# A change to a kernel

A Trainium2 kernel in raw Bass. Each change is traced through the code before it is run; then its result is given, and at the end why.

## The inputs

From the reference program:

~~~python
D_MODEL = 1024
BATCH = 1
SEQ = 256
DEPTH = 2
DEC_BATCH = 8
DEC_SEQ = 8
PAST_LEN = 2048
PAGE_SIZE = 128
N_A_LAYERS = DEPTH // 2
N_B_LAYERS = DEPTH - N_A_LAYERS
SSM_EXPAND = 2
D_INNER = SSM_EXPAND * D_MODEL
SSM_HEAD_DIM = 64
SSM_HEADS = D_INNER // SSM_HEAD_DIM
SSM_GROUPS = 8
SSM_HEADS_PER_GROUP = SSM_HEADS // SSM_GROUPS
D_STATE = 128
CONV_W = 4
CONV_DIM = D_INNER + 2 * SSM_GROUPS * D_STATE
IN_PROJ_DIM = D_INNER + CONV_DIM + SSM_HEADS
SSD_CHUNK = 128
HEAD_DIM = 64
DIL_PATTERNS = ((128, 1), (512, 4), (2048, 16))
N_DIL = len(DIL_PATTERNS)
HEADS_PER_BRANCH = D_MODEL // (2 * HEAD_DIM)
KV_PER_BRANCH = 2
Q_PER_KV = HEADS_PER_BRANCH // KV_PER_BRANCH
N_Q_HEADS = N_DIL * HEADS_PER_BRANCH
N_KV_HEADS = N_DIL * KV_PER_BRANCH
ATTN_OUT_DIM = HEADS_PER_BRANCH * HEAD_DIM
WIN_MAX = max(w for w, _ in DIL_PATTERNS)
WIN_BUF = min(WIN_MAX, PAST_LEN)
ROPE_DIM = HEAD_DIM // 4
ROPE_THETA = 500000.0
Q_BLOCK = 128
PEER_HEADS = 8
PEER_N_KEYS = 128
~~~

The reference program's inputs, by name, type and shape:

~~~text
x_prompt: float32 [1, 256, 1024]
x_sample: float32 [8, 8, 1024]
state_conv: float32 [1, 8, 3, 4096]
state_ssm: float32 [1, 8, 32, 64, 128]
cache_k: float32 [8, 2048, 6, 64]
cache_v: float32 [8, 2048, 6, 64]
p_prompt: float32 [2, 1, 256, 256]
p_sample: float32 [2, 8, 8, 256]
norm_mix: float32 [2, 1024]
norm_ffn: float32 [2, 1024]
norm_ple: float32 [2, 1024]
ssm_w_in: float32 [1, 1024, 6176]
ssm_conv_w: float32 [1, 4, 4096]
ssm_conv_b: float32 [1, 4096]
ssm_dt_bias: float32 [1, 32]
ssm_a_log: float32 [1, 32]
ssm_d: float32 [1, 32]
ssm_norm: float32 [1, 2048]
ssm_w_out: float32 [1, 2048, 1024]
kv_norm: float32 [1024]
w_kv: float32 [1024, 768]
k_norm: float32 [64]
w_q: float32 [1, 1024, 1536]
q_norm: float32 [1, 64]
w_o: float32 [1, 512, 1024]
peer_w_query: float32 [2, 1024, 2048]
peer_sub_keys: float32 [2, 2, 128, 128]
peer_u: float32 [2, 16384, 1024]
peer_v: float32 [2, 16384, 1024]
ple_w_proj: float32 [2, 256, 1024]
ple_w_gate: float32 [2, 1024, 1024]
~~~

## The kernel

This version passes the check below. Parts that the changes do not touch are left out, as marked.

~~~python
import numpy as np
import concourse.bass as bass
import concourse.mybir as mybir
from concourse.alu_op_type import AluOpType as ALU
from contextlib import ExitStack
ACT = mybir.ActivationFunctionType
AX = mybir.AxisListType
F32 = mybir.dt.float32
U32 = mybir.dt.uint32
I32 = mybir.dt.int32
D = 1024
KD = D // 128
NTOK = 320
ROWS = (128, 128, 64)
OFF = (0, 128, 256)
GROUP_TILES = {"P": (0, 1), "S": (2,)}
ALL = (0, 1, 2)
# ... lines 18 to 23 left out
PLE = 256
EPS = 1e-6
# ... lines 26 to 80 left out
        self.sem, self.n, self.counts = sem, 0, counts
# ... lines 82 to 86 left out
    def at(self, key):
        return self.sem, self.counts[key]
# ... lines 89 to 94 left out
def build(nc, I, O, counts):
# ... lines 96 to 98 left out
    with ctx:
        sb = lambda name, shape, dt=F32: ctx.enter_context(nc.sbuf_tensor(name, shape, dt))
# ... lines 101 to 110 left out
        uT = sb("uT", [128, 16, NTOK])
        wring = sb("wring", [128, NW, 2048])
        gain = sb("gain", [128, 2, D])
        small = sb("small", [128, 1280])
        arena = sb("arena", [128, ARENA])
        banks = ctx.enter_context(nc.psum_tensor("banks", [128, NB, 512], F32))
# ... lines 117 to 131 left out
        def claim(pe, key):
            b = turn[0] % ring[0]
            turn[0] += 1
            bank_uses[b] += 1
            jobs[key] = b, bank_uses[b]
            if bank_uses[b] > 1:
                pe.wait_ge(bank_free[b].sem, bank_uses[b] - 1)
            return banks[:, b, :]
        def full(key):
            return bank_full[jobs[key][0]].sem, 1
# ... lines 142 to 144 left out
        def filled(eng, key):
            eng.wait_ge(*full_at(key))
            return banks[:, jobs.get(key, (0, 1))[0], :]
        def free(key):
            return bank_free[jobs.get(key, (0, 1))[0]].sem, 1
        def freed(key):
            b, n = jobs.get(key, (0, 1))
            return bank_free[b].sem, n
# ... lines 153 to 159 left out
        def plan_weight(key, matrix, row0, col0, cols, rows=512):
# ... lines 161 to 244 left out
        BLOCKS = (128, 128, 64)
# ... lines 246 to 262 left out
        for ph in range(7):
# ... lines 264 to 284 left out
        pT = area(10304, 2, 128)
        p_rows = area(10560, PLE)
        sgate = area(10816, 512)
        gate_w = area(0, 8, D)
        proj_w = area(8192, 2, D)
# ... lines 290 to 322 left out
        rows_buf = area(SEL + 5888, PSLOTS, D)
        assert SEL + 5888 + PSLOTS * D <= ARENA
# ... lines 325 to 336 left out
        stt2 = small[:, 1112:1136]
# ... lines 338 to 348 left out
            return key_halves[p % 2][b2][:, b, :]
        vnew = gain[:, :, :].rearrange("p s d -> p (s d)")[:, 0:1536].rearrange("p (c n) -> p c n", c=4)
        masks = uT[:, 8:16, :].rearrange("p k t -> p (k t)")
        pmask = (masks[:, 768:1152], masks[:, 0:768])
        smask = masks[:, 768:768 + SCOLS]
        qvar, qrstd, qtmp = (small[:, 104 + 90 * i:194 + 90 * i].rearrange("p (t h) -> p t h", t=3) for i in range(3))
        so = small[:, 680:808]
# ... lines 356 to 361 stand in the diff
        h_in = [signal(f"h_loaded{t}") for t in range(3)]
        gain_in = [signal(f"gain_loaded{i}") for i in range(2)]
        cst_in = signal("constants_loaded")
        rows_in = signal("conv_rows_loaded")
        dtw_in = signal("dt_weights_loaded")
        vec_in = signal("head_vectors_loaded")
        h0_in = [signal(f"state_loaded{i}") for i in range(3)]
# ... lines 369 to 374 left out
        prow_in = signal("ple_rows_loaded")
# ... lines 376 to 382 left out
        sums_closed = signal("expert_sums_closed")
        vnew_in = signal("new_values_moved")
        stored = signal("outputs_stored")
        last_ple_in = signal("last_ple_weights_loaded")
        act_order, dve_order, pool_order = signal("scalar_step"), signal("vector_step"), signal("pool_step")
        act_done, dve_done, pool_done = signal("scalar_result"), signal("vector_result"), signal("pool_result")
        def stepper(eng, order):
            def s(ins, sig=None, key=None):
                sig = sig or order
                ins.then_inc(*sig.mark(key))
                eng.wait_ge(sig.sem, sig.n)
            def freeing(ins, key):
                ins.then_inc(*free(key))
                eng.wait_ge(*freed(key))
# ... lines 397 to 420 left out
        def _(pe):
            def transposes(key, pieces):
                bank = claim(pe, key)
                for col, src in pieces:
                    r, c = src.shape[0], src.shape[-1]
                    mm = pe.transpose(bank[0:c, col:col + r], src, ident[0:r, 0:r])
                mm.then_inc(*full(key))
# ... lines 428 to 434 left out
            def norm_taken(key, tiles=ALL):
                for t in tiles:
                    for half in range(2):
                        pe.wait_ge(*freed(("uT", key, t, half)))
            def norm_transposes(key, tiles=ALL):
                norm_turns(key, tiles)
                norm_taken(key, tiles)
            def project_block(key, n, kchunks, tiles=ALL):
                acc = {t: claim(pe, (key, n, t)) for t in tiles}
                for half in range(kchunks // 4):
                    w = weight(pe, (key, n, half), (key, n, tiles[-1]))
                    for t in tiles:
# ... lines 447 to 450 left out
                        if kk == kchunks - 1:
                            mm.then_inc(*full((key, n, t)))
# ... lines 453 to 458 left out
            for t in range(3):
# ... lines 460 to 463 left out
                mm.then_inc(*full(("dt", t)))
# ... lines 465 to 478 left out
            for n in range(8):
                w = [weight(pe, ("xbc", n, half), ("xbc", 4 * n + 3)) for half in range(2)]
                for j in range(4):
# ... lines 482 to 485 left out
                    mm.then_inc(*full(("xbc", 4 * n + j)))
# ... lines 487 to 498 left out
            def sample_states(g):
                x = step_of(2, g) % 2
                pe.wait_ge(*pool_done.at(("ctm", g)))
                for i in range(2):
                    for q in range(2):
                        pe.wait_ge(*freed(("h0T", 2 * g + i, q)))
# ... lines 505 to 509 left out
                mm.then_inc(*full(("inter", 2, g)))
                pe.wait_ge(*dve_done.at(("bm", g)))
                for i in range(2):
                    for q in range(2):
# ... lines 514 to 516 left out
                        mm.then_inc(*full(("hupd", 2 * g + i, q)))
            def scan_front(t, g):
# ... lines 519 to 524 left out
                mm.then_inc(*full(("seg", t, g)))
                bank = claim(pe, ("cb", t, g))
                pe.matmul(bank[0:R, 0:R], bcT[:, g, tok], bcT[:, 8 + g, tok], start=True, stop=True)\
                  .then_inc(*full(("cb", t, g)))
            def final_state(g):
                pe.wait_ge(*freed(("state", 1, g)))
                transposes(("hfin", g), [(i * 128, hT[:, g, i * 128:(i + 1) * 128]) for i in range(2)])
            def scan_back(t, g):
                R, x = ROWS[t], step_of(t, g) % 2
                if t == 1:
                    pe.wait_ge(*freed(("state", 0, g)))
                    bank = claim(pe, ("inter", t, g))
                    pe.matmul(bank[:, 0:256], bcT[:, 8 + g, OFF[t]:OFF[t] + R], hT[:, g, :], start=True, stop=True)\
                      .then_inc(*full(("inter", t, g)))
# ... lines 539 to 544 left out
                mm.then_inc(*full(("y", t, g)))
                if t == 2:
                    sample_states(g)
                if t < 2:
                    bank = claim(pe, ("state", t, g))
                    pe.matmul(bank[:, 0:256], btok[:, t, g * 128:(g + 1) * 128], xdtt[:, x, :], start=True, stop=True)\
                      .then_inc(*full(("state", t, g)))
# ... lines 552 to 561 left out
            def scores(l, t, quads):
                for q in quads:
# ... lines 564 to 574 left out
                    mm.then_inc(*full(("score", l, t, q)))
            def first_queries(n):
                w = [weight(pe, ("query0", n, half), ("q", 4 * n + 3)) for half in range(2)]
                for j in range(4):
# ... lines 579 to 582 left out
                    mm.then_inc(*full(("q", 4 * n + j)))
            def first_scores(q):
                for b in range(4 * q, 4 * q + 4):
                    pe.wait_ge(*freed(("q", b)))
                scores(0, 0, [q])
            def after_sample_turn(g):
                if g == 0:
                    turn_sub_keys(0)
                    for t in range(2):
                        for q in range(4):
                            pe.wait_ge(*freed(("yT", t, q)))
                if g < 2:
                    project_block("out", g, 16, (0, 1))
                if g == 2:
                    pe.wait_ge(*freed(("sk", 0)))
# ... lines 598 to 602 left out
            for q in range(6):
                for t in range(3):
                    pe.wait_ge(*freed(("tok", q, t)))
            pe.wait_ge(*dve_done.at("da"))
            pe.wait_ge(*dve_done.at(("silu", CONV_BLKS - 1)))
            for t in range(3):
# ... lines 609 to 612 left out
                pe.matmul(bank[0:R, 64:96], ones[0:R, 0:R], da[0:R, t, :], start=True, stop=True)\
                  .then_inc(*full(("cum", t)))
            bank = claim(pe, "ec")
            for hd in range(HEADS):
                rows, k = slice(64 * (hd % 2), 64 * (hd % 2) + 64), hd // 2
                mm = pe.matmul(bank[rows, k * 8:(k + 1) * 8], da[0:64, 2, hd:hd + 1].to_broadcast([64, 64]),
                               cst[0:64, C_BM:C_BM + 8], start=True, stop=True)
            mm.then_inc(*full("ec"))
# ... lines 621 to 651 left out
            def query(t, b):
# ... lines 653 to 658 left out
                mm.then_inc(*full(("q1", t, b)))
            def ask_rows():
                for i in range(19):
                    if i < 8:
                        project_half("query12", ASK_ORDER[i // 2], i % 2, 2)
                    if i in (3, 5, 7, 9):
                        m = (i - 3) // 2
                        pe.wait_ge(*freed(("query12", ASK_ORDER[m], 2)))
                        transposes(("q1", 2, m), [(j * 128, q_rows[0:64, m % 3, j * 128:(j + 1) * 128]) for j in range(4)])
                    if i in (7, 11):
                        for m in range((i - 3) // 2):
                            pe.wait_ge(*freed(("q1", 2, m)))
                        scores(1, 2, [(i - 7) // 4])
                    yield
            def ask(t):
# ... lines 674 to 677 left out
                for i in range(27 if t < 2 else 0):
                    if i < 16:
                        query(t, i)
                    if t == 0 and i == 4:
                        pe.wait_ge(*freed(("sk", 1)))
                    if i in (5, 9, 13, 17):
                        for b in range(i - 5, i - 1):
                            pe.wait_ge(*freed(("q1", t, b)))
# ... lines 686 to 695 left out
            def project_half(key, n, half, t, kchunks=KD):
# ... lines 697 to 707 left out
                if kk == kchunks - 1:
                    mm.then_inc(*full((key, n, t)))
            def embed(l, t):
                R = ROWS[t]
                pe.wait_ge(*prow_in.at((l, t)))
# ... lines 713 to 715 left out
                pe.wait_ge(*freed(("pT", l, t)))
                if (l, t) == (1, 0):
                    pe.wait_ge(*last_ple_in.at("all"))
                for n in range(2):
# ... lines 720 to 723 left out
                    mm.then_inc(*full((f"pproj{l}", n, t)))
# ... lines 725 to 730 left out
            def prompt_scores(t, hd):
                r, j = divmod(hd, 4)
                rows, K = slice(64 * r, 64 * r + 64), 128 * (t + 1)
                per = 3 if t == 0 else 2
                for c in range(t + 1):
# ... lines 736 to 739 left out
                    mm.then_inc(*full(("s", t, hd, c)))
            def prompt_turn(t, hd):
                x, n = hd % 2, 3 * (t + 1)
                pe.wait_ge(*act_done.at(("p", t, hd)))
# ... lines 744 to 746 left out
            def prompt_values(t, hd):
                r, x, n = hd // 4, hd % 2, 3 * (t + 1)
                for c in range(t + 1):
                    pe.wait_ge(*freed(("pt", t, hd, c)))
# ... lines 751 to 755 left out
                mm.then_inc(*full(("o", t, hd)))
            def prompt_attention(t):
# ... lines 758 to 773 left out
                pe.wait_ge(*freed(("oT", t)))
# ... lines 775 to 779 left out
            def sample_scores(p):
                for c in range(7):
                    pe.wait_ge(*freed(("kc", p, c)))
                for c in range(4):
                    bank = claim(pe, ("ss", p, c))
                    for b2 in range(2):
                        rows, q = slice(64 * b2, 64 * b2 + 64), qst[:, :, 2 * p + b2, :]
# ... lines 787 to 793 left out
                    mm.then_inc(*full(("ss", p, c)))
            def sample_turn(p):
                pe.wait_ge(*act_done.at(("sp", p)))
# ... lines 797 to 801 left out
            def sample_values(p):
                for c in range(4):
                    pe.wait_ge(*freed(("spt", p, c)))
# ... lines 805 to 808 left out
                for b2 in range(2):
                    rows = slice(64 * b2, 64 * b2 + 64)
# ... lines 811 to 815 left out
                mm.then_inc(*full(("so", p)))
# ... lines 817 to 842 left out
            def chain(t):
# ... lines 844 to 868 left out
                for g in range(4):
                    pe.wait_ge(*freed(("qk", t, g)))
# ... lines 871 to 884 left out
            def combine(n, at):
                l, t = UNITS[n]
                if at == 0 and n > 0:
                    pe.wait_ge(*dve_done.at(("h", "peer") + UNITS[n - 1]))
                if at % BATCH == 0:
                    pe.wait_ge(*act_done.at(("placed", n, at // BATCH)))
# ... lines 891 to 903 left out
                else:
                    for half in range(2):
                        mm = pe.matmul(sum_banks[0][64 * half:64 * half + 64, :], ident[0:64, 0:64],
                                       h[0:64, 2, half * 512:(half + 1) * 512], start=False, stop=True, skip_group_check=True)
                mm.then_inc(*sums_closed.mark((l, t)))
            def late():
                for q in range(4):
                    pe.wait_ge(*freed(("yT", 2, q)))
# ... lines 912 to 918 left out
                for i in range(8):
                    for b in (2 * i, 2 * i + 1):
                        w = [weight(pe, ("queryS", b // 4, half), ("qS", b | 3)) for half in range(2)]
                        bank = claim(pe, ("qS", b))
                        for k in range(KD):
                            mm = pe.matmul(bank[:, 0:64], w[k // 4][:, k % 4, (b % 4) * 128:(b % 4 + 1) * 128],
                                           uT[:, k, 256:320], start=(k == 0), stop=(k == KD - 1))
                        mm.then_inc(*full(("qS", b)))
                    yield
                yield
                for b in range(16):
                    pe.wait_ge(*freed(("qS", b)))
# ... lines 931 to 938 left out
            def beside(ph):
                if ph == 0:
                    yield from both(late(), first_select())
                elif ph == 1:
                    yield from second_select
                    yield from select(0, 2)
                elif ph < 5:
# ... lines 946 to 951 stand in the diff
            ring[0] = 4
# ... lines 953 to 958 stand in the diff
                advance(side)
                if ph < 6:
# ... lines 961 to 982 stand in the diff
                if last is not None:
                    sp.wait_ge(*u_ready.at(last))
                sp.dma_start(gain[:, i, :], row.to_broadcast([128, D])).then_inc(*gain_in[i].mark(name, 16))
            for t in range(3):
                src = I["x_prompt"][0, OFF[t]:OFF[t] + 128, :] if t < 2 else I["x_sample"].rearrange("b s d -> (b s) d")
                sp.dma_start(h[0:ROWS[t], t, :], src).then_inc(*h_in[t].mark("x", 16))
            load_gain(0, "mix0", I["norm_mix"][0:1, :])
# ... lines 990 to 996 left out
            sp.wait_ge(*dve_done.at("small"))
            sp.dma_start(small[:, 1136:1184], I["angles"]).then_inc(angles_in.sem, 16)
# ... lines 999 to 1004 left out
            for q in range(8):
                sp.wait_ge(*freed(("newst", q)))
                cols = slice(q * 512, (q + 1) * 512)
                sp.dma_start(O["prompt_conv"][0, 0, :, cols], newst[0:3, q, :]).then_inc(*newst_out.mark(by=16))
                sp.dma_start(O["sample_conv"][0, :, :, cols].rearrange("b w c -> (b w) c"), newst[3:27, q, :])\
                  .then_inc(*newst_out.mark("all", 16))
            load_weights(sp, load_index[("out", 1, 0)])
            def store_state(blk):
                sp.wait_ge(*dve_done.at(("hnew", blk)))
                sp.dma_start(O["sample_ssm"][0, :, 2 * blk:2 * blk + 2, :, :].rearrange("b h p n -> (h p) b n"),
                             hnew[:, blk % 2, :, :]).then_inc(*hnew_out[blk % 2].mark(blk, 16))
            for t in range(3):
                for half in range(2):
                    sp.wait_ge(*full_at(("uT", "mix0", t, half)))
# ... lines 1019 to 1024 left out
            def store_final(g):
                sp.wait_ge(*freed(("hfin", g)))
                sp.dma_start(O["prompt_ssm"][0, 0, 4 * g:4 * g + 4, :, :].rearrange("(i h) p n -> (h p) i n", i=2),
# ... lines 1028 to 1035 left out
                store_final(g)
            for g in range(8):
                for blk in (2 * g, 2 * g + 1):
                    if blk + 3 < 16:
                        load_state(blk + 3)
                    store_state(blk)
                if g < 6:
# ... lines 1043 to 1050 stand in the diff
            load_weights(sp, load_index[("queryS", 0, 0)])
            for n in range(2):
                sp.wait_ge(*full_at(("outS", n, 2)))
            sp.dma_start(masks[:, 0:768], I["masks"][:, 384:1152]).then_inc(*masks_in.mark("P", 16))
            sp.dma_start(masks[:, 768:1152], I["masks"][:, 0:384]).then_inc(*masks_in.mark("P", 16))
            def load_ple_rows(l, t, last=None):
                src = I["p_prompt"][l, 0, OFF[t]:OFF[t] + 128, :] if t < 2 else I["p_sample"][l].rearrange("b s d -> (b s) d")
                if last is not None:
                    sp.wait_ge(*full_at(("pT",) + last))
                sp.dma_start(p_rows[0:ROWS[t], :], src).then_inc(*prow_in.mark((l, t), 16))
            def store_heads(t):
                sp.wait_ge(*dve_done.at(("rope", t)))
                for name, src in (("k", qkn[:, NQH:, :].rearrange("p h d -> p (h d)")), ("v", kvs[:, t, 384:768])):
                    dst = O["prompt_" + name][0, OFF[t]:OFF[t] + 128] if t < 2 else O["sample_" + name].rearrange("b s h d -> (b s) h d")
                    sp.dma_start(dst.rearrange("t h d -> t (h d)"), src[0:ROWS[t], :]).then_inc(*stored.mark(("heads", t), 16))
            def load_cache(p, w, halves=(0, 1)):
                name, ready = ("cache_k", "cache_v")[w], (keys_in[p % 2], values_in)[w]
                for b2 in halves:
                    rows = I[name][2 * p + b2]
                    dst = key_halves[p % 2][b2] if w == 0 else cache[:, 1, 13 * b2:13 * b2 + 13, :]
                    last = key_block(p, 13 * b2 + 12) if w == 0 else dst[:, 12, :]
                    cut = lambda r, g: r[:, :, 2 * g:2 * g + 2, :].rearrange("b m h d -> m b (h d)")
                    sp.dma_start(dst[:, 0:4, :], cut(rows[PAST - 512:, :, :].rearrange("(b m) h d -> b m h d", m=128), 1))\
                      .then_inc(*ready.mark(by=16))
                    sp.dma_start(dst[:, 4:12, :], cut(rows.rearrange("(m b) h d -> b m h d", b=16)[0:8], 2))\
                      .then_inc(*ready.mark(by=16))
                    sp.dma_start(last, rows[PAST - 128:, 0:2, :].rearrange("m h d -> m (h d)")).then_inc(*ready.mark(p, by=16))
            kv_norm = I["kv_norm"].rearrange("(a d) -> a d", a=1)
            ffn_user = ("ffn0", 2)
            for t in range(3):
# ... lines 1081 to 1084 left out
                load_gain(PLE_SLOT, f"ple0{t}", I["norm_ple"][0:1, :], ("mix1", t - 1) if t else None)
# ... lines 1086 to 1118 left out
            load_gain(PLE_SLOT, "ple10", I["norm_ple"][1:2, :])
            load_ple_rows(1, 0, (0, 2))
            sp.wait_ge(*full_at(("score", 1, 2, 1)))
            sp.dma_start(proj_w, I["ple_w_proj"][1].rearrange("(k p) n -> p k n", p=128)).then_inc(*last_ple_in.mark(by=16))
            for half in range(2):
                sp.dma_start(gate_w[:, 4 * half:4 * half + 4, :],
                             I["ple_w_gate"][1, half * 512:(half + 1) * 512, :].rearrange("(k p) n -> p k n", p=128))\
                  .then_inc(*last_ple_in.mark("all", 16))
            for t in range(3):
                gain_in[PLE_SLOT].counts[f"ple1{t}"] = gain_in[PLE_SLOT].n
                if t:
# ... lines 1130 to 1136 stand in the diff
        @block.scalar
        def _(act):
            s, freeing = stepper(act, act_order)
            def square(key, t, ready):
                act.wait_ge(*ready)
                s(act.activation(u[0:ROWS[t], t, :], h[0:ROWS[t], t, :], ACT.Square,
                                 accum_out=ssq[0:ROWS[t], t:t + 1]), squares, (key, t))
            def take_turned(key, t):
                for half in range(2):
                    bank = filled(act, ("uT", key, t, half))
                    freeing(act.activation(uT[:, 4 * half:4 * half + 4, OFF[t]:OFF[t] + ROWS[t]],
                                           bank.rearrange("p (j r) -> p j r", j=4)[:, :, 0:ROWS[t]], ACT.Copy),
                            ("uT", key, t, half))
            def norm(key, ready, tiles=ALL):
                act.wait_ge(*dve_done.at("small"))
                for t in tiles:
                    square(key, t, ready(t))
                for t in tiles:
                    take_turned(key, t)
            norm("mix0", lambda t: h_in[t].at("x"))
            act.wait_ge(vec_in.sem, 48)
            s(act.activation(a_bc, a_bc, ACT.Exp), act_done, "a")
            act.wait_ge(*dve_done.at("dt_abs"))
            s(act.activation(dtmp, dtmp, ACT.Exp, scale=-1.0))
            s(act.activation(dtmp2, dtmp, ACT.Ln, bias=1.0), act_done, "dt_ln")
            for n in range(4):
                for t in range(3):
                    bank = filled(act, ("z", n, t))
                    s(act.activation(z[0:ROWS[t], t, n * 512:(n + 1) * 512], bank[0:ROWS[t], :], ACT.Tanh, scale=0.5),
                      act_done, ("ztanh", n, t))
                if n == 0:
                    for half in range(2):
                        bank = filled(act, ("rows", half))
                        freeing(act.activation(stT[:, 16 * half:16 * half + 16, :],
                                               bank[:, 0:464].rearrange("p (j r) -> p j r", j=16), ACT.Copy), ("rows", half))
                    bank = filled(act, "ng")
                    freeing(act.activation(ngT, bank[:, 0:16], ACT.Copy), "ng")
            def conv_tanh(b):
                act.wait_ge(*dve_done.at(("conv", b)))
                s(act.activation(sg[:, b % 3, :], cacc[:, b % 3, :], ACT.Tanh, scale=0.5), act_done, ("ctanh", b))
            def take_tokens(n):
                for t in range(3):
                    bank = filled(act, ("tok", n, t))
                    dst = xs[t][0:ROWS[t], n * 512:(n + 1) * 512] if n < 4 else btok[0:ROWS[t], t, (n - 4) * 512:(n - 3) * 512]
# ... lines 1181 to 1235 left out
            for n in range(3 * GROUPS):
# ... lines 1237 to 1258 left out
                s(act.activation(yt[0:R, x, :], z[0:R, t, g * 256:(g + 1) * 256], ACT.Square,
                                 accum_out=gvar[0:R, t, g:g + 1]), act_done, ("gsq", t, g))
# ... lines 1261 to 1318 left out
            def embed(l, t):
# ... lines 1320 to 1329 left out
                def gate_tanh(n):
                    bank = filled(act, (f"pgate{l}{t}", n, t))
                    if n == 1:
                        act.wait_ge(*dve_done.at(("ple", l, 0, t)))
# ... lines 1334 to 1409 left out
            def chain(t):
# ... lines 1411 to 1435 left out
                for g in range(4):
                    bank = filled(act, ("qk", t, g)).rearrange("p (j r) -> p j r", j=4)
                    if g == 3:
                        dst = kT[:, :, OFF[t]:OFF[t] + R] if t < 2 else kTs
# ... lines 1440 to 1442 left out
                    else:
                        if g == 0:
                            act.wait_ge(*dve_done.at("qst_zero"))
                        for r in range(2):
                            rows = slice(64 * r, 64 * r + 64)
                            dst = qst[rows, g, :, 32 * r:32 * r + 32].rearrange("p b (j i) -> p b j i", j=4)
# ... lines 1449 to 1465 left out
            def take_coefficients(n):
# ... lines 1467 to 1470 left out
                else:
                    s(act.activation(coefT[0:64, 0:64], bank[0:m, 0:64], ACT.Copy))
                    freeing(act.activation(coefT[64:128, 0:64], bank[0:m, 64:128], ACT.Copy), ("coefT", l, t))
            def place_batch(n, batch):
# ... lines 1475 to 1478 left out
                elif n > 0:
                    act.wait_ge(*sums_closed.at(UNITS[n - 1]))
                else:
                    act.wait_ge(*dve_done.at("place_zero"))
                s(act.activation(place_spots(t, batch), batch_tokens(t, batch), ACT.Copy), act_done, ("placed", n, batch))
            def late():
# ... lines 1485 to 1487 left out
                for i in range(9):
                    for b in (2 * i - 2, 2 * i - 1):
                        if b >= 0:
                            bank = filled(act, ("qS", b))
                            freeing(act.activation(qTS[:, b, :], bank[:, 0:64], ACT.Copy), ("qS", b))
# ... lines 1493 to 1507 left out
                elif ph < 5:
                    yield from chain(ph - 2)
                else:
                    yield from embed(1, ph - 5)
            for ph in range(7):
                side = beside(ph)
# ... lines 1514 to 1519 stand in the diff
                advance(side)
                if ph < 6:
# ... lines 1522 to 1535 stand in the diff
            def tell(key):
                s(dve.tensor_copy(small[:, 1200:1201], cst[:, 0:1]), dve_done, key)
            def rsqrt(r, v, tmp):
                s(dve.tensor_scalar(tmp.bitcast(U32), v.bitcast(U32), 1, None, ALU.logical_shift_right))
                s(dve.tensor_scalar(r.bitcast(I32), tmp.bitcast(I32), -1.0, float(0x5F3759DF), ALU.mult, ALU.add))
                for _ in range(3):
                    s(dve.tensor_tensor(tmp, r, r, ALU.mult))
                    s(dve.tensor_tensor(tmp, tmp, v, ALU.mult))
                    s(dve.tensor_scalar(tmp, tmp, -0.5, 1.5, ALU.mult, ALU.add))
                    s(dve.tensor_tensor(r, r, tmp, ALU.mult))
            def norm(key, i, tiles=ALL, name=None, fresh=True):
                c = slice(tiles[0], tiles[-1] + 1)
                if fresh:
                    dve.wait_ge(*squares.at((key, tiles[-1])))
                    s(dve.tensor_scalar(var[:, c], ssq[:, c], 1.0 / D, EPS, ALU.mult, ALU.add))
                    rsqrt(rstd[:, c], var[:, c], nwt[:, c])
                dve.wait_ge(*gain_in[i].at(name or key))
                for t in tiles:
                    R = ROWS[t]
                    s(dve.scalar_tensor_tensor(u[0:R, t, :], h[0:R, t, :], rstd[0:R, t:t + 1], gain[0:R, i, :],
                                               ALU.mult, ALU.mult), u_ready, (key, t))
            s(dve.memset(small[:, :], 0.0), dve_done, "small")
            norm("mix0", 0)
# ... lines 1559 to 1563 left out
            dve.wait_ge(*act_done.at("dt_ln"))
# ... lines 1565 to 1573 left out
            for n in range(4):
                for t in range(3):
                    zz = z[0:ROWS[t], t, n * 512:(n + 1) * 512]
                    dve.wait_ge(*act_done.at(("ztanh", n, t)))
# ... lines 1578 to 1580 left out
            def conv(b):
                dve.wait_ge(*freed(("xbc", b)))
                if b >= 3:
                    dve.wait_ge(*act_done.at(("ctanh", b - 3)))
# ... lines 1585 to 1594 left out
            def silu(b):
                dve.wait_ge(*act_done.at(("ctanh", b)))
# ... lines 1597 to 1601 left out
                dst = xc[:, b % 8, :] if b < 16 else bcT[:, b - 16, :]
# ... lines 1603 to 1618 left out
            def mix(n):
# ... lines 1620 to 1623 left out
                dve.wait_ge(*freed(("seg", t, g)))
                d = dec[0:R, x, 0:4 * R].rearrange("p (j r) -> p j r", j=4)
                s(dve.tensor_tensor(d, d, repeat(cbm[0:R, x, 0:R], 4), ALU.mult), dve_done, ("m", t, g))
            def scale_rows(t):
                R = ROWS[t]
                dve.wait_ge(*act_done.at(("gsq", t, GROUPS - 1)))
# ... lines 1630 to 1641 left out
            def add_to_h(key, l, t, n):
                hh = h[0:ROWS[t], t, n * 512:(n + 1) * 512]
# ... lines 1644 to 1666 left out
            def pick_quad(l, t, q):
                x, n = (3 * l + t) % 2, 2 * TOPK
                ks = slice(n * q, n * q + n)
                dve.wait_ge(*freed(("score", l, t, q)))
# ... lines 1671 to 1712 left out
            for n in range(3 * GROUPS):
# ... lines 1714 to 1737 left out
                if n >= 2:
                    dve.wait_ge(*act_done.at(("gsq", (n - 2) // 8, (n - 2) % 8)))
# ... lines 1740 to 1776 left out
            def finish_select(l, t):
# ... lines 1778 to 1780 left out
                dve.wait_ge(*act_done.at(("gate_exp", l, t)))
# ... lines 1782 to 1799 left out
            def dot(n, at):
                (l, t), (k, use) = UNITS[n], turn_of["u", n, at]
                dve.wait_ge(gathered[k].sem, 16 * (use + 1))
                dve.scalar_tensor_tensor(rows_buf[:, k, :], rows_buf[:, k, :], 1.0, u_now, ALU.mult, ALU.mult,
                                         accum_out=pact[:, n % 2, at:at + 1]).then_inc(slot_free[k].sem, 1)
            def gelu(n):
# ... lines 1806 to 1815 left out
                dve.wait_ge(*act_done.at(("gelu_tanh", l, t)))
# ... lines 1817 to 1822 left out
            def take_peer(l, t):
                dve.wait_ge(*sums_closed.at((l, t)))
# ... lines 1825 to 1838 left out
            def embed(l, t):
# ... lines 1840 to 1842 left out
                for n in range(2):
                    for _ in range(3 if n == 0 else 2):
                        yield
                    dve.wait_ge(*freed((f"pgate{l}{t}", n, t)))
# ... lines 1847 to 1849 left out
                    hh = h[0:R, t, n * 512:(n + 1) * 512]
                    s(dve.tensor_tensor(hh, hh, gt, ALU.add), dve_done, ("ple", l, n, t))
                yield
            def normalise_heads(t):
# ... lines 1854 to 1858 left out
                if t > 0:
                    dve.wait_ge(*stored.at(("heads", t - 1)))
                for g in range(3):
                    src = q_raw[0:R, g * 512:(g + 1) * 512].rearrange("p (r j d) -> p r j d", r=2, j=4)
                    dst = qkn[0:R, 8 * g:8 * g + 8, :].rearrange("p (j r) d -> p r j d", r=2)
# ... lines 1864 to 1895 left out
            def prompt_out(t, hd):
                x = hd % 2
                dve.wait_ge(*act_done.at(("p", t, hd)))
# ... lines 1899 to 1915 left out
            def sample_max(p):
                if p == 0:
                    dve.wait_ge(*masks_in.at("S"))
                    dve.wait_ge(*stored.at(("heads", 2)))
# ... lines 1920 to 1927 left out
            def sample_out(p):
                dve.wait_ge(*act_done.at(("sp", p)))
# ... lines 1930 to 1935 left out
            def sample_back(p):
                bank = filled(dve, ("soT", p))[:, 0:128].rearrange("p (b r c f i) -> p b r c f i", b=2, r=2, c=2, f=2)
                for r in range(2):
                    for f in range(2):
                        for c in range(2):
                            src = bank[64 * r:64 * r + 64, :, r, c, f, :]
                            dst = uT[64 * f:64 * f + 64, 2 * r + c, 256 + 16 * p:272 + 16 * p].rearrange("p (b i) -> p b i", b=2)
# ... lines 1943 to 1964 left out
            def chain(t):
# ... lines 1966 to 1968 left out
                dve.wait_ge(*full_at(("uT", "kv", t, 1)))
# ... lines 1970 to 1975 left out
                dve.wait_ge(*act_done.at(("qsq", t)))
                s(dve.tensor_reduce(qvar[0:R, t, 0:NQH], sq_q[0:R], AX.X, ALU.add))
                s(dve.tensor_reduce(qvar[0:R, t, NQH:], sq_k[0:R], AX.X, ALU.add))
                if t == 2:
                    dve.wait_ge(*stored.at(("heads", 1)))
# ... lines 1981 to 2015 left out
                elif ph < 5:
                    yield from chain(ph - 2)
                else:
                    yield from embed(1, ph - 5)
            s(dve.memset(place, 0.0), dve_done, "place_zero")
            for ph in range(7):
# ... lines 2022 to 2027 stand in the diff
                        if at + 1 == BLOCKS[UNITS[n][1]]:
# ... lines 2029 to 2044 stand in the diff
            for slot in range(4):
                s(pool.memset(raw[:, slot, 0:3], 0.0))
            for half in range(2):
                pool.wait_ge(*freed(("rows", half)))
            for b in range(CONV_BLKS):
                if b >= 4:
                    pool.wait_ge(*dve_done.at(("conv", b - 4)))
                q = raw[:, b % 4, 259:347].rearrange("p (b w) -> p b w", b=8)
                s(pool.tensor_copy(q[:, :, 0:3], stT[:, b, 0:24].rearrange("p (b w) -> p b w", b=8)), pool_done, ("rawstate", b))
                pool.wait_ge(*freed(("xbc", b)))
# ... lines 2055 to 2058 left out
            for n in range(3 * GROUPS):
                t, g = divmod(n, GROUPS)
                R, x = ROWS[t], n % 2
                pool.wait_ge(*freed(("cum", t)))
                pool.wait_ge(*freed(("tok", g // 2, t)))
# ... lines 2064 to 2074 left out
                if t == 2:
# ... lines 2076 to 2080 left out
                    pool.wait_ge(*freed("ec"))
                    for i in range(2):
# ... lines 2083 to 2085 left out
                        hh = h0[blk % 3]
# ... lines 2087 to 2093 left out
            for ph in range(7):
                for kind, n, at in phase_blocks(ph):
                    (l, t), (k, use) = UNITS[n], turn_of[kind, n, at]
                    if kind == "u":
                        if at % (2 * TOPK) == 0:
                            pool.wait_ge(*dve_done.at(("expert", l, t, at // (2 * TOPK))))
                        rows = expert[:, n % 2, at:at + 1]
                    else:
                        if at == 0:
                            pool.wait_ge(*dve_done.at(("rowsel", l, t)))
                        rows = rowsel[:, n % 3, token(t, at):token(t, at) + 1]
# ... lines 2105 to 2113 left out
OUTPUTS = [("y_prompt", (1, 256, 1024)), ("y_sample", (8, 8, 1024)), ("prompt_conv", (1, 1, 3, 4096)),
# ... lines 2115 to 2117 left out
def kernel(**inputs):
# ... lines 2119 to 2124 left out
    def program(counts):
        nc = bacc.Bacc("TRN2", target_bir_lowering=False, num_devices=1, dynamic_dma_scratch_size=8192)
        I = {n: nc.dram_tensor(n, a.shape, F32, kind="ExternalInput").ap() for n, a in arrays.items()}
        O = {n: nc.dram_tensor("out_" + n, shape, F32, kind="ExternalOutput").ap() for n, shape in OUTPUTS}
# ... lines 2129 to 2134 left out
~~~

## The check

Each version is built for the chip and then run in the instruction-level simulator with its race detector on. The run must end, and the outputs must be finite and agree with the reference within bounds. A version can fail by a data race, a semaphore race, a deadlock, NaN or inf, wrong values, a read of memory that it has not written, or a refusal by the build. The simulator fills memory that was never written with NaN and refuses most reads of bytes that still belong to an earlier tile.

## Change 1, to the kernel above

~~~diff
--- before.py
+++ after.py
@@ -356,6 +356,9 @@
         gq, gk = small[:, 808:872], small[:, 872:936]
         negmax, rz, zsum = small[:, 936:940], small[:, 940:944], small[:, 944:952]
         angles = small[:, 1136:1184].rearrange("p (t c f) -> p t c f", t=3, c=2)
+        last_u, last_h, last_gain = u[:, 2, 0:512], u[:, 2, 512:1024], u[:, 0, 512:1024]
+        last_ssq, last_tmp, last_rstd = (small[:, 1184 + i:1185 + i] for i in range(3))
+        LAST_PROJ_AT = BLOCKS[2] - 6
         PLE_SLOT, KV_SLOT, MIX_SLOT, FFN_SLOT = 0, 1, 0, 1
         sum_banks = (banks[:, 6, :], banks[:, 7, :])
         u_now = banks[:, 4:6, :].rearrange("p b n -> p (b n)")
@@ -946,6 +949,16 @@
                     yield from chain(ph - 2)
                 else:
                     yield from embed(1, ph - 5)
+            def last_projection():
+                pe.wait_ge(*prow_in.at((1, 2)))
+                transposes(("pT", 1, 2), [(c * 128, p_rows[0:64, c * 128:(c + 1) * 128]) for c in range(2)])
+                pe.wait_ge(*freed(("pT", 1, 2)))
+                proj = claim(pe, ("last_proj",))
+                for k in range(2):
+                    for n in range(2):
+                        mm = pe.matmul(proj[64 * n:64 * n + 64, :], pT[:, k, 0:64], proj_w[:, k, n * 512:(n + 1) * 512],
+                                       start=(k == 0), stop=(k == 1))
+                mm.then_inc(*full(("last_proj",)))
             open_bank = [None]
             for b in (6, 7):
                 pe.wait_ge(bank_free[b].sem, bank_uses[b])
@@ -953,6 +966,8 @@
             for ph in range(7):
                 side = beside(ph)
                 for i, (kind, n, at) in enumerate(phase_blocks(ph)):
+                    if ph == 6 and at == LAST_PROJ_AT:
+                        last_projection()
                     if kind == "v":
                         combine(n, at)
                     advance(side, due(ph, i))
@@ -961,22 +976,17 @@
                     l, t = UNITS[ph]
                     pe.wait_ge(*dve_done.at(("coef", l, t)))
                     transposes(("coefT", l, t), [(0, coef[:, ph % 2, 0:HPT[t] * TOPK])])
-            pe.wait_ge(*prow_in.at((1, 2)))
-            transposes(("pT", 1, 2), [(c * 128, p_rows[0:64, c * 128:(c + 1) * 128]) for c in range(2)])
-            norm_transposes("ple1", (2,))
-            pe.wait_ge(*freed(("pT", 1, 2)))
+            pe.wait_ge(*dve_done.at("last_u"))
+            for m in range(2):
+                transposes(("last_hT", m), [(j * 128, last_u[:, (2 * m + j) * 128:(2 * m + j + 1) * 128]) for j in range(2)])
             gate = claim(pe, ("last_gate",))
-            for k in range(KD):
+            for at, k in enumerate((0, 4, 1, 5, 2, 6, 3, 7)):
+                if at % 4 == 0:
+                    pe.wait_ge(*freed(("last_hT", at // 4)))
                 for n in range(2):
                     mm = pe.matmul(gate[64 * n:64 * n + 64, :], uT[:, k, 256:320], gate_w[:, k, n * 512:(n + 1) * 512],
                                    start=(k == 0), stop=(k == KD - 1))
             mm.then_inc(*full(("last_gate",)))
-            proj = claim(pe, ("last_proj",))
-            for k in range(2):
-                for n in range(2):
-                    mm = pe.matmul(proj[64 * n:64 * n + 64, :], pT[:, k, 0:64], proj_w[:, k, n * 512:(n + 1) * 512],
-                                   start=(k == 0), stop=(k == 1))
-            mm.then_inc(*full(("last_proj",)))
         @block.sync
         def _(sp):
             def load_gain(i, name, row, last=None):
@@ -1043,8 +1053,12 @@
                     load_weights(sp, load_index[("out", 0, 0)] + (8, 10, 14, 16, 18, 20)[g])
             def store_tokens(t):
                 sp.wait_ge(*dve_done.at(("ple", 1, 1, t)))
-                dst = O["y_prompt"][0, OFF[t]:OFF[t] + 128, :] if t < 2 else O["y_sample"].rearrange("b s d -> (b s) d")
-                sp.dma_start(dst, h[0:ROWS[t], t, :]).then_inc(stored.sem, 16)
+                if t < 2:
+                    sp.dma_start(O["y_prompt"][0, OFF[t]:OFF[t] + 128, :], h[:, t, :]).then_inc(stored.sem, 16)
+                else:
+                    for n in range(2):
+                        sp.dma_start(O["y_sample"].rearrange("b s d -> (b s) d")[:, n * 512:(n + 1) * 512],
+                                     last_h[64 * n:64 * n + 64, :]).then_inc(stored.sem, 16)
             sp.wait_ge(*freed(("yT", 2, 3)))
             sp.dma_start(gq, I["q_norm"].to_broadcast([128, 64])).then_inc(qk_gain_in.sem, 16)
             sp.dma_start(gk, I["k_norm"].rearrange("(a d) -> a d", a=1).to_broadcast([128, 64])).then_inc(qk_gain_in.sem, 16)
@@ -1130,7 +1144,7 @@
                     load_ple_rows(1, t, (1, t - 1))
                     store_tokens(t - 1)
             store_tokens(2)
-            sp.wait_ge(stored.sem, 144)
+            sp.wait_ge(stored.sem, 160)
             sp.wait_ge(*newst_out.at("all"))
             for g in (6, 7):
                 sp.wait_ge(*hfin_out[g % 2].at(g))
@@ -1514,6 +1528,10 @@
                 for i, (kind, n, at) in enumerate(phase_blocks(ph)):
                     if kind == "u" and at + 1 == BLOCKS[UNITS[n][1]]:
                         tanh_of(n)
+                    if ph == 6 and at == LAST_PROJ_AT:
+                        bank = filled(act, ("pT", 1, 2))
+                        freeing(act.activation(pT[:, :, 0:64], bank[:, 0:256].rearrange("p (c r) -> p c r", c=2)[:, :, 0:64],
+                                               ACT.Copy), ("pT", 1, 2))
                     if kind == "v" and at % BATCH == 3 and BATCH < at < BLOCKS[UNITS[n][1]] - BATCH:
                         place_batch(n, at // BATCH + 1)
                     advance(side, due(ph, i))
@@ -1522,14 +1540,18 @@
                     take_coefficients(ph)
                     for batch in range(2):
                         place_batch(ph, batch)
-            square("ple1", 2, dve_done.at(("h", "peer", 1, 2)))
-            bank = filled(act, ("pT", 1, 2))
-            freeing(act.activation(pT[:, :, 0:64], bank[:, 0:256].rearrange("p (c r) -> p c r", c=2)[:, :, 0:64], ACT.Copy),
-                    ("pT", 1, 2))
-            take_turned("ple1", 2)
+            act.wait_ge(*sums_closed.at((1, 2)))
+            s(act.activation(u[:, 0, 0:512], sum_banks[0], ACT.Square, accum_out=last_ssq), act_done, "last_ssq")
+            s(act.activation(last_h, sum_banks[0], ACT.Copy), act_done, "last_h")
+            turned = uT[:, 0:8, 256:320].rearrange("p (h j) r -> p j h r", h=2)
+            for m in range(2):
+                bank = filled(act, ("last_hT", m))
+                freeing(act.activation(turned[:, 2 * m:2 * m + 2], bank[:, 0:256].rearrange("p (j h r) -> p j h r", j=2, h=2),
+                                       ACT.Copy), ("last_hT", m))
             bank = filled(act, ("last_gate",))
             act.wait_ge(*dve_done.at(("ple", 1, 1, 1)))
-            freeing(act.activation(sgate, bank, ACT.Tanh, scale=0.5), ("last_gate",))
+            act.wait_ge(*dve_done.at("last_rstd"))
+            freeing(act.activation(sgate, bank, ACT.Tanh, scale=last_rstd), ("last_gate",))
         @block.vector
         def _(dve):
             s, freeing = stepper(dve, dve_order)
@@ -2022,6 +2044,11 @@
                 side = beside(ph)
                 if ph < 6:
                     show_u(ph)
+                else:
+                    dve.wait_ge(*gain_in[PLE_SLOT].at("ple10"))
+                    for n in range(2):
+                        rows = slice(64 * n, 64 * n + 64)
+                        s(dve.tensor_copy(last_gain[rows, :], gain[rows, PLE_SLOT, n * 512:(n + 1) * 512]))
                 for i, (kind, n, at) in enumerate(phase_blocks(ph)):
                     if kind == "u":
                         dot(n, at)
@@ -2029,16 +2056,21 @@
                             gelu(n)
                     advance(side, due(ph, i))
                 advance(side)
-                if ph > 0:
+                if 0 < ph < 6:
                     take_peer(*UNITS[ph - 1])
-            norm("ple1", PLE_SLOT, (2,), "ple12")
+            dve.wait_ge(*sums_closed.at((1, 2)))
+            s(dve.tensor_tensor(last_u, sum_banks[0], last_gain, ALU.mult), dve_done, "last_u")
+            dve.wait_ge(*act_done.at("last_ssq"))
+            for n in range(2):
+                s(dve.tensor_tensor(last_tmp[64 * n:64 * n + 64], last_ssq[0:64], last_ssq[64:128], ALU.add))
+            s(dve.tensor_scalar(last_ssq, last_tmp, 1.0 / D, EPS, ALU.mult, ALU.add))
+            rsqrt(last_rstd, last_ssq, last_tmp)
+            s(dve.tensor_scalar(last_rstd, last_rstd, 0.5, None, ALU.mult), dve_done, "last_rstd")
             dve.wait_ge(*freed(("last_gate",)))
-            s(dve.tensor_scalar(sgate, sgate, 0.5, 0.5, ALU.mult, ALU.add))
             bank = filled(dve, ("last_proj",))
-            freeing(dve.tensor_tensor(sgate, sgate, bank, ALU.mult), ("last_proj",))
-            for n in range(2):
-                hh = h[0:64, 2, n * 512:(n + 1) * 512]
-                s(dve.tensor_tensor(hh, hh, sgate[64 * n:64 * n + 64, :], ALU.add), dve_done, ("ple", 1, n, 2))
+            freeing(dve.scalar_tensor_tensor(sgate, sgate, 1.0, bank, ALU.add, ALU.mult), ("last_proj",))
+            dve.wait_ge(*act_done.at("last_h"))
+            s(dve.scalar_tensor_tensor(last_h, sgate, 0.5, last_h, ALU.mult, ALU.add), dve_done, ("ple", 1, 1, 2))
         @block.gpsimd
         def _(pool):
             s, freeing = stepper(pool, pool_order)
~~~

### Trace

1. The hunks, in order.
- Names: `last_u`, `last_h` are `u[:, 2, 0:512]` and `u[:, 2, 512:1024]`; `last_gain` is `u[:, 0, 512:1024]`; three `small` columns 1184 to 1186; `LAST_PROJ_AT` = 64 − 6 = 58.
- PE: `last_projection` (jobs `("pT",1,2)`, `("last_proj",)`) is called in phase 6 at `at == 58`.
- PE tail: two `("last_hT", m)` transposes replace `norm_transposes("ple1", (2,))`; the gate matmuls run in k order 0,4,1,5,2,6,3,7.
- SP: `store_tokens(2)` becomes two DMAs from `last_h`; the final wait goes from 144 to 160.
- ACT: the pT copy moves into phase 6; the tail reads `sum_banks[0]` twice, copies `last_hT` into `uT`, and scales Tanh by `last_rstd`.
- DVE: `last_gain` copies at the start of phase 6; `take_peer(1, 2)` is dropped; a new tail reads `sum_banks[0]` and forms `last_rstd` and `last_h`.

2. Ring banks, with `ring[0] = 4`. Let `("pT",1,2)` take bank b. Then `last_proj` takes b+1, `last_hT` 0 and 1 take b+2 and b+3, and `last_gate` takes b again. That bank was freed by ACT's pT copy, so the claim passes. `last_proj` stays held until DVE's `freeing(...)` at the end and is not reclaimed in the tail. The side job `embed(1, 1)` also claims banks in phase 6. If four claims followed block 58, one would wait on `last_proj` for ever. When those claims fall depends on `due` and `embed`, which are left out. Also left out is whether phase 6 holds `at == 58` only once.

3. `pT` and `p_rows`. ACT now overwrites `pT[:, :, 0:64]` inside phase 6. PE's `pproj1` matmuls for t=1 read `pT`. If they are issued before `last_projection`, the copy waits on `full(("pT",1,2))`, from a later PE instruction, and matmuls complete in program order. Whether they come earlier is again set by `due`. `prow_in.at((1,2))` follows `load_ple_rows(1, 2, (1, 1))`, which waits only on `full_at(("pT",1,1))` and on `store_tokens(0)` before it. No cycle is visible there.

4. The `stored` count. Three `store_heads` calls with two DMAs each give 6 × 16 = 96. Three token stores gave 48, making the old 144. Now there are four token DMAs: 96 + 64 = 160, matching the new wait.

5. Accumulation flags of `last_gate`. `start=(k == 0)` falls on at=0, the first matmul for each n. `stop=(k == 7)` falls on at=7, the last. n=0 writes partitions 0–63 and n=1 writes 64–127, which are different quadrants, so the second start leaves the first group's bits alone. `last_proj` has the same split.

6. Layout. `sum_banks[0]` holds token r, column half h on partition 64h + r, as the closing matmul in `combine` shows; that matmul also adds `h`. `last_gain[64n:64n+64]` gets `gain[rows, PLE_SLOT, n*512:...]`, which matches. A transpose of `last_u[:, c*128:(c+1)*128]` with c = 2m + j gives columns (h, r), holding feature h·512 + c·128 + p, which is chunk k = 4h + c. `turned` splits k as `(h j)` with j of size 4, and `turned[:, 2m:2m+2]` takes c = 2m, 2m+1. So m=0 fills k = 0,4,1,5 and m=1 fills 2,6,3,7. The waits at at=0 and at=4 on `freed(("last_hT", at // 4))` cover exactly these chunks.

7. Arithmetic. The gate is (h·gain)·W, without rstd. The per-token rstd is applied through `scale=last_rstd`, already halved, giving tanh(0.5·rstd·gate). Then (tanh + 1)·proj·0.5 + h equals sigmoid·proj + h, the old result. `last_tmp` is written on both halves before `tensor_scalar` reads it. `small` was zeroed at the start, and columns 1184–1186 lie just past `angles` (1136:1184) and below 1200.

8. Two engines on bank 6. PE closes the sum with `mm.then_inc(*sums_closed.mark((l, t)))`. ACT runs `act.wait_ge(*sums_closed.at((1, 2)))` and then reads `sum_banks[0]` in the Square and in the Copy. DVE runs `dve.wait_ge(*sums_closed.at((1, 2)))` and then reads `sum_banks[0]` in `tensor_tensor(last_u, ...)`. Does any wait order these reads? DVE waits on `"last_ssq"` only after its read, and ACT waits on a DVE signal only later, through `last_hT`. Both reads cover all four quadrants of `banks[:, 6, :]`. The Trainium skill, "PSUM — Partial Sum Buffer", states that two engines on one bank and quadrant collide, reads against reads included. The removed `take_peer(1, 2)` was DVE's reader, and ACT formerly squared `h` in SBUF after `("h","peer",1,2)`. The two reads are unordered on every schedule, which makes a PSUM bank conflict in the run.

9. Operands of the new DVE instructions.
- `tensor_tensor(last_u, sum_banks[0], last_gain)`: one PSUM input, one SBUF input, legal.
- `scalar_tensor_tensor(sgate, sgate, 1.0, bank)`: one PSUM input, legal.
- The final one: `sgate` and `last_h` both start at partition 0.
- `tensor_tensor(last_tmp[...], last_ssq[0:64], last_ssq[64:128], ALU.add)`: both inputs are in `small`, which is SBUF, and start at partitions 0 and 64.

The Trainium skill, "VectorE: DVE Perf Modes", says the compiler back end compares the start partitions of the SBUF inputs of `tensor_tensor` and refuses them with NCC_IBIR297 when they differ. That rule alone would refuse this line.

10. This must be tested against the removed code. There `s(dve.tensor_tensor(hh, hh, sgate[64 * n:64 * n + 64, :], ALU.add), ...)` at n=1 had `hh = h[0:64, 2, ...]` at partition 0 and `sgate[64:128]` at partition 64. `sgate` is `area(10816, 512)` in `arena`, which is SBUF. `h` is a DMA target and a matmul moving operand, so it is also SBUF. That version was built and passed, which is direct evidence that this build, with `target_bir_lowering=False`, admits two SBUF inputs starting at 0 and 64. The refusal of step 9 is therefore not expected. The hang rule for such an instruction needs a following DVE instruction with no wait on it. Here `s(...)` waits on each instruction's own completion, so that is closed too.

11. Aliases in `u`. `last_gain` overwrites `u[:, 0, 512:1024]` at the start of phase 6. The last readers are PE's `ple1` transposes of tile 0 in phase 5, and the lines ordering them against DVE are left out. ACT's Square writes `u[:, 0, 0:512]` after `sums_closed`, which follows those transposes in PE order. `last_u` and `last_h` are disjoint columns, and PE reads `last_u` after `"last_u"`. SP reads `last_h` after `("ple",1,1,2)`, marked on its last writer. `sgate` is rewritten only after `("ple",1,1,1)`.

12. Weighing. Counts, layout, flags and arithmetic close. The quadrant mismatch is the only candidate for refusal, and step 10 sets it aside. The ring deadlock and the `pT` and `last_gain` orderings rest on unseen lines. The unordered ACT and DVE reads of bank 6 follow from printed lines, since both engines are released by the same increment. The forecast is a PSUM bank conflict reported as a race in the tail, with a pass possible only if the simulator lets read against read through.

Verdict before the run: it fails with a data race (chance of passing: 27 in 100).

### Result

The version failed with a data race.

~~~text
PsumBankConflict: PSUM bank conflict (core 0): Activation READ(banks) and the earlier DVE READ(banks) both use PSUM bank 6, partitions 0-31, and nothing orders them: the earlier instruction is DVE instruction #2795 and engine Activation is only synchronized with DVE instructions through #2791.
Prior Instruction I-15070 : DVE TensorTensor wait:S[expert_sums_closed]>=6 out=[dt.float32@u_set+2048:[[3072, 128], [1, 512]]] in=[dt.float32@banks_set+3072:[[4096, 128], [1, 512]], dt.float32@u_set+512:[[3072, 128], [1, 512]]] op=AluOpType.mult  update:S[vector_result]++1
Current Instruction I-8772 : ACT Activation wait:S[expert_sums_closed]>=6 out=[dt.float32@u_set:[[3072, 128], [1, 512]], dt.float32@small_set+1184:[[1280, 128], [1, 1]]] in=[dt.float32@banks_set+3072:[[4096, 128], [1, 512]], 0, 1, 0] func=ActivationFunctionType.Square  update:S[scalar_result]++1
~~~

## Trying a fix

Step 8 found this fault: the Activation Square and DVE TensorTensor #2795 both read bank 6 after `expert_sums_closed` reaches 6, and Activation knows DVE only through #2791. Making ACT wait for `"last_u"` orders both ACT reads and lets DVE feed the transposes first.

~~~diff
--- before.py
+++ after.py
@@ -1542,4 +1542,5 @@
                         place_batch(ph, batch)
             act.wait_ge(*sums_closed.at((1, 2)))
+            act.wait_ge(*dve_done.at("last_u"))
             s(act.activation(u[:, 0, 0:512], sum_banks[0], ACT.Square, accum_out=last_ssq), act_done, "last_ssq")
             s(act.activation(last_h, sum_banks[0], ACT.Copy), act_done, "last_h")
~~~

The wait precedes both ACT reads of bank 6, and DVE reads that bank no more after `last_u`. No cycle arises: DVE reaches `last_u` from `sums_closed` alone and waits for `last_ssq` afterwards. No count changes. The remaining risk is in the tail: `last_proj` keeps a ring bank, so any ring claim between it and the tail would make the `last_gate` claim, or an earlier one, wait for ever. Left-out lines decide that, but a pass is likely. Chance of passing: 82 in 100.

The patched version passed the check.

The patched version passes, so the bank 6 conflict is gone and the ring deadlock that the forecast left open does not occur; no chip ran it. The patch cures the fault. It gives up only the overlap of ACT's Square and Copy with DVE's read, which one bank does not allow anyway.

## Why change 1 failed

The rule that decides the case is in the message and in the Trainium skill, "PSUM — Partial Sum Buffer": two engines on one bank and quadrant collide, reads against reads included. Before the change, ACT's `square("ple1", 2, dve_done.at(("h", "peer", 1, 2)))` read `h` in SBUF after a DVE signal, and the dropped `take_peer(1, 2)` was the DVE step that waited on the sums. The rest of its body is left out. The changed ACT tail reads the bank itself, beside DVE's `tensor_tensor`, and nothing orders the two.

A chip would be harmed when the reads overlap: the same page reports a `PSUM_COLLISION` error and wrong data for colliding readers (not run here).

The trace in hindsight. Step 8 decided it. Steps 2, 3 and 11 rested in part on left-out lines (`due`, `embed`, the ordering of `last_gain`). The patch touches none of them and the patched version passes, so the ring deadlock and the `pT` and `last_gain` races do not arise in the simulator. The patched version keeps the add of `last_ssq[0:64]` and `last_ssq[64:128]`, so this build admits it, as step 10 inferred; that settles nothing about the chip. The pass also agrees with the count 160 and with the layout and arithmetic of steps 6 and 7.

To carry over. When a change gives a PSUM bank a reader or writer on a second engine, check that any two accesses by different engines to one quadrant of it are ordered, by a wait on the other's completion or through a chain of such waits. A shared wait on the producer's semaphore orders neither after the other, and unordered accesses by two engines to one bank and quadrant are a conflict even when both are reads.
